# A change to a kernel

A Trainium2 kernel in raw Bass. Each change is traced through the code before it is run; then its result is given, and at the end why.

## The inputs

From the reference program:

~~~python
D_MODEL = 1024
BATCH = 1
SEQ = 256
DEPTH = 2
PLE_DIM = 256
D_FF = 2816
D_RNN = D_MODEL
RNN_BLOCKS = 16
RNN_BW = D_RNN // RNN_BLOCKS
CONV_W = 4
RG_C = 8.0
N_HEADS = 8
HEAD_DIM = 128
D_ATTN = N_HEADS * HEAD_DIM
Q_BLOCK = 128
N_IN = 2 * D_RNN + 3 * D_ATTN + N_HEADS + 2 * D_MODEL
EPS = 1e-6
GRID_W = 64
CTX_LEN = 256
CONV_WIDTH = 31
CONV_PAD = (CONV_WIDTH - 1) // 2
N_Q_HEADS = 16
N_KV_HEADS = 4
HEAD_DIM_2 = 64
WINDOW = 128
BLOCK = 128
ROPE_BASE = 10000.0
NORM_EPS = 1e-6
N_MOD = 9
N_CONV_LAYERS = (DEPTH + 1) // 2
N_ATTN_LAYERS = DEPTH // 2
Q_DIM = N_Q_HEADS * HEAD_DIM_2
KV_DIM = N_KV_HEADS * HEAD_DIM_2
_drawn_inputs = setup_inputs
def setup_inputs(seed=0):
    out = dict(first_inputs(seed))
    for name, value in second_inputs(seed + 1).items():
        if name != "x":
            out[name + "_2"] = value
    return out
def setup_inputs(seed=0):
    import zlib
    import numpy as np
    out = dict(_drawn_inputs(seed))
    spreads = {}
    factors = {'merge_b': 8.0,
     'rg_ba': 24.613,
     'rg_bx': 8.0,
     'q_norm': 5.802,
     'k_norm': 6.455,
     'ple_norm': 4.62,
     'ple_b_gate': 8.0,
     'conv_pw1_b_2': 8.0,
     'conv_dw_b_2': 5.441,
     'conv_ln_g_2': 2.688,
     'conv_ln_b_2': 7.131,
     'conv_pw2_b_2': 4.57,
     'attn_sink_2': 8.0}
    for name, (base, spread) in spreads.items():
        noise = np.random.default_rng([zlib.crc32(name.encode()), seed]).standard_normal(out[name].shape)
        drawn = base * np.exp(spread * noise) if base else spread * noise
        out[name] = __import__('jax').numpy.asarray(drawn.astype(out[name].dtype))
    for name, factor in factors.items():
        out[name] = (out[name] * factor).astype(out[name].dtype)
    return out
~~~

## The kernel

This version passes the check below. Parts that the changes do not touch are left out, as marked.

~~~python
import numpy as np
import concourse.bass as bass
from concourse import mybir
F32 = mybir.dt.float32
F32R = mybir.dt.float32r
ALU = mybir.AluOpType
ACT = mybir.ActivationFunctionType
AX_X = mybir.AxisListType.X
P = 128
T = 256
D = 1024
C = D // P
DEPTH = 2
# ... lines 14 to 33 left out
FFN_UNITS = 34
K_MIX, K_FFN2, K_PLE, K_LAYER = FFN_UNITS, FFN_UNITS + 40, 2 * FFN_UNITS + 40, 2 * FFN_UNITS + 48
K_SECOND = DEPTH * K_LAYER
K2_CONV, K2_PW2 = K_SECOND + FFN_UNITS, K_SECOND + FFN_UNITS + 8
K2_FFN2 = K2_PW2 + 4
K2_L1 = K2_FFN2 + FFN_UNITS
K2_KV = K2_L1 + FFN_UNITS
K2_Q, K2_WO, K2_FFN4 = K2_KV + 2, K2_KV + 6, K2_KV + 10
# ... lines 42 to 57 left out
BATCHES = batch_places()
PLACES = [k for places in BATCHES for k in places]
assert len(PLACES) == 2 * MOD_UNITS and PLACES == sorted(PLACES)
BATCH_AT = {places[0]: b for b, places in enumerate(BATCHES) if places[0] == places[-1]}
# ... lines 62 to 65 left out
SUM_AT = {places[-1]: b for b, places in SPREAD.items()}
P_TURN_AT, P_HIGH_AT, P_LOW_AT = ({l * K_LAYER + K_FFN2 + j: l for l in range(DEPTH)} for j in (26, 28, 29))
# ... lines 68 to 78 stand in the diff
RAW_OF_MOD = {i: r for r, (k, i) in enumerate(RING) if i is not None}
class Unit:
    def __init__(self, k):
        self.k = k
        self.par = k % 2
        self.raw = RAW_OF_UNIT.get(k, 0)
        self.slot = self.raw % 4
    def later(self, by):
# ... lines 87 to 94 stand in the diff
        for first in FFN_STARTS:
# ... lines 96 to 104 left out
    def lo_done(self, t):
        return 2 * self.k + t + 9
    def mm_done(self, t):
        return 2 * self.k + t + 9
    def banks_free(self):
        return self.k // 2 + 1
    def read_out(self):
        return self.k // 2 + 2
# ... lines 113 to 151 left out
    tok = np.arange(T)
    d = i % HD
    place = np.where((d // 32)[:, None] == 0, (tok // 64)[None, :], (tok % 64)[None, :]).astype(np.float32)
# ... lines 155 to 165 left out
def build(nc, A, out):
    off = [(nc.sbuf_base + 31) // 32 * 32]
    def sb(name, shape, dt=F32, at=None):
        size = 4 * int(np.prod(shape[1:]))
        where = off[0] if at is None else at
        if at is None:
            off[0] += (size + 31) // 32 * 32
        return nc.alloc_sbuf_tensor_at(name, shape, dt, offset=where)
# ... lines 174 to 181 stand in the diff
        hl_ctx_at = off[0] - 4 * C * T
        edges = sb("edges", [P, 7 * P], at=hl_ctx_at)
        fh_at = off[0]
        Fh = sb("Fh", [P, 2, C, T], F32R)
        fl_at = off[0]
        Fl = sb("Fl", [P, 2, C, T], F32R)
# ... lines 188 to 201 left out
        wh = sb("wh", [P, 2, C, 256], F32R)
        wl = sb("wl", [P, 2, C, 256], F32R)
# ... lines 204 to 212 left out
        Pp = sb("Pp", [P, 2, 512])
# ... lines 214 to 218 left out
        par = sb("par", [P, PAR_TILES, P])
# ... lines 220 to 261 left out
        ps = ctx.enter_context(nc.psum_tensor("ps", [P, 8, 512], F32))
        def sem(name):
            return ctx.enter_context(nc.semaphore(name))
        raw_full = [sem(f"raw_full{i}") for i in range(4)]
        hi_done, lo_done, mm_done = sem("hi_done"), sem("lo_done"), sem("mm_done")
        banks_free = [sem(f"banks_free{i}") for i in range(2)]
# ... lines 268 to 271 left out
        sqa_done, sqm_done = sem("sqa_done"), sem("sqm_done")
# ... lines 273 to 275 left out
        sq_done, ss_done, std_done, hp_done, hh_done, h_done = (
            sem(n) for n in ("sq_done", "ss_done", "std_done", "hp_done", "hh_done", "h_done"))
# ... lines 278 to 284 left out
        qk_sq, qk_ss, qk_std = sem("qk_sq"), sem("qk_ss"), sem("qk_std")
        f_mm, f_in, f_abs = sem("f_mm"), sem("f_in"), sem("f_abs")
        y_done, yh_done, ya_done = sem("y_done"), sem("yh_done"), sem("ya_done")
        wfh_done, wfs_there, low_there, rq_there, dneg_there, bc_done, qkn_done, s_done, nmax_done, exp_done, pn_done, tr_done, pt_done, pv_done, oh_done, \
            o_done = (sem(n) for n in ("wfh_done", "wfs_there", "low_there", "rq_there", "dneg_there", "bc_done", "qkn_done", "s_done", "nmax_done", "exp_done",
                                       "pn_done", "tr_done", "pt_done", "pv_done", "oh_done", "o_done"))
        r_done = sem("r_done")
# ... lines 292 to 298 stand in the diff
        shifted_in = [sem(f"shifted_in{i}") for i in range(2)]
        shifted_in_act = [sem(f"shifted_in_act{i}") for i in range(2)]
        cv_done, mu_mm, cen_done, csq_done, var_mm, mean_there, var_there, mb_done, cstd_done, z_done, zt_done, zp_done, zh_done, z_there = (
            sem(n) for n in ("cv_done", "mu_mm", "cen_done", "csq_done", "var_mm", "mean_there", "var_there", "mb_done", "cstd_done",
# ... lines 303 to 318 left out
        def twice(ap):
# ... lines 320 to 325 stand in the diff
            return w[:, 0:kc_n, P * t:P * t + P]
        def sums_at(b):
            return sums_of[list(SPREAD).index(b) % 2]
        def squares_of(i, n, roomy=False, on_pe=False):
            if n == T:
                return Tt[:, i % 2 if on_pe else min(i, 1), :].rearrange("p (s t n) -> p s t n", s=1, t=2)
            if roomy and i in (1, 2):
                return Gb[:, 4 * (i - 1):4 * i, :].rearrange("p (s t) n -> p s t n", s=2)
            return (Pp if i == 0 else Tt)[:].rearrange("p s (t n) -> p s t n", t=2)
# ... lines 335 to 354 left out
        def _(sp):
# ... lines 356 to 382 left out
            def wait_for_slot(u):
# ... lines 384 to 386 left out
                if i is None:
                    sp.wait_ge(lo_done, Unit(k).lo_done(1))
                elif i in ADDED:
                    sp.wait_ge(mod_added, ADDED[i] + 1)
# ... lines 391 to 397 stand in the diff
                    rows = A["ada_w_2"][u.l].rearrange("(c p) n -> p c n", p=P)
# ... lines 399 to 409 left out
            def load_cols(u, w, col, kc=C, k0=0, before_member=None):
                rows = w.rearrange("(c p) n -> p c n", p=P)
                wait_for_slot(u)
                for h in (1, 0):
                    a, n = h * (kc // 2), kc // 2
                    sp.dma_start(raw[:, u.slot, a:a + n, :], rows[:, k0 + a:k0 + a + n, col:col + 256]) \
                        .then_inc(raw_full[u.slot], 16)
                load_members(u.k, before_member)
# ... lines 418 to 476 left out
            pw2 = A["conv_pw2_w_2"][0]
            def spread_taps(j):
                sp.wait_ge(u_done, j + 1)
                if j >= 2:
                    sp.wait_ge(dw_mm, j - 1)
                for g in range(2):
                    for r in range(QUAD):
                        sp.dma_start(shifted[32 * r:32 * r + 32, j % 2, g, :, :],
                                     upad[32 * g:32 * g + 32, j % 2, :, r:r + SHIFTED]).then_inc(shifted_in[j % 2], 16)
            for j in range(C):
                if j >= 6:
# ... lines 488 to 496 stand in the diff
            for i, j in enumerate((4, 5, 0, 1, 2, 3)):
                load_cols(Unit(K2_KV + i), A["attn_w_qkv_2"][0], 256 * j)
# ... lines 499 to 510 left out
        def _(pe):
            pe.sem_inc(mm_done, 8)
            pe.sem_inc(rg_mm, 1)
            pe.sem_inc(f_mm, 1)
            def keep_busy(b, n):
                for _ in range(n):
# ... lines 517 to 529 stand in the diff
                    for kc in range(kc_n):
# ... lines 531 to 549 left out
            def part(buf, n, s=0):
                if n == T:
                    return lambda kc: buf[:, s, kc, :]
                return lambda kc: buf[:, 0:2, kc, :]
            def h_ready(norm):
                return lambda kc: pe.wait_ge(h_done, norm * C + (kc + 1))
            def sum_rows(b, ap, n, start, stop):
                for g in range(4):
                    mm = nc.tensor.matmul(ps[32 * g:32 * g + 32, b, 0:n // 4], ones[:, 0:32], quarter(ap, g, n),
# ... lines 559 to 569 stand in the diff
            def sum_squares(norm, i):
                pe.wait_ge(sq_done, norm * 4 + (i + 1))
# ... lines 572 to 581 left out
            def modulation(b, ms):
                for m in ms:
                    u = ModUnit(b, m)
                    if m == 0:
                        if b == 0:
                            pe.wait_ge(c_there, 1)
                        else:
                            pe.wait_ge(mod_kept, b)
                    pe.wait_ge(raw_full[u.slot], u.raw_full())
                    for kc in range(C):
                        j = kc % 4
                        mm = nc.tensor.matmul(ps[32 * j:32 * j + 32, 5, 0:256],
                                              cs[:, kc, 2 * (BATCH - 1 - m):2 * (BATCH - 1 - m) + 32], raw[:, u.slot, kc, :],
                                              start=(m == 0 and kc < 4), stop=(m == BATCH - 1 and kc >= 4))
                    mm.then_inc(mod_mm, 1)
# ... lines 597 to 605 left out
            def turn_modulation(b):
                pe.wait_ge(mod_copied, b + 1)
                if b >= 1:
                    pe.wait_ge(mod_kept, b)
                for t in range(2):
                    mm = nc.tensor.matmul(ps[:, 5, T + 2 * BATCH * t:T + 2 * BATCH * (t + 1)],
                                          mod_rows[:, P * t:P * (t + 1)], co[:, CO_SUM:CO_SUM + 2 * BATCH],
                                          start=True, stop=True)
# ... lines 614 to 626 stand in the diff
                    mm = nc.tensor.transpose(ps[:, 7, i * P:(i + 1) * P], ptok[:, i % 2, (i // 2) * P:(i // 2 + 1) * P],
# ... lines 628 to 642 left out
            def ffn(k, fi, hn, n, after, next_stage=None, norm=None):
# ... lines 644 to 650 stand in the diff
                                linear(u, part(uh, n, 1), part(ul, n, 1), n, ready=u_ready(norm), together=False,
                                       between=norm_between(0, 12, 15))
                            else:
# ... lines 654 to 662 stand in the diff
                                pe.wait_ge(f_done, done + (kc + 1))
# ... lines 664 to 669 stand in the diff
                            turn_patch(P_TURN_AT[u.k])
# ... lines 671 to 877 left out
            keep_busy(6, 5)
            sums(9, False, 512)
# ... lines 880 to 886 stand in the diff
            def place_taps():
                for g in range(4):
                    for r in range(QUAD):
                        taps = par_taps[:, 0:8 * QUAD * QUADS].rearrange("p (q r c) -> p q r c", r=QUAD, c=C)[:, :, r, :]
                        mm = nc.tensor.matmul(ps[32 * r:32 * r + 32, 6, QUADS * C * g:QUADS * C * (g + 1)]
                                              .rearrange("p (q c) -> p q c", c=C),
                                              ident[:, 32 * g:32 * g + 32], taps, start=True, stop=True)
                mm.then_inc(taps4_mm, 1)
# ... lines 895 to 914 left out
            def moments(j):
                pe.wait_ge(cen_done if j < 2 else cv_done, j + 1)
                sum_rows(6, QK[:, :, j, :], 512, j == 0, j == C - 1)
# ... lines 918 to 926 stand in the diff
# ... lines 927 to 943 left out
            turn_modulation(BATCH_AT[K2_PW2])
# ... lines 945 to 952 stand in the diff
            pe.wait_ge(ro_in, 16)
            def rotate(i, src):
                ue = Unit(K2_KV if i == 0 else K2_Q + i - 1)
                pe.wait_ge(banks_free[ue.par], ue.read_out())
                if i >= 2:
                    pe.wait_ge(rot_done, i - 1)
                nc.tensor.matmul(two(ps[:, rot_bank(i), :]), ro[:, RO_ROT:RO_ROT + P], src, start=True, stop=True) \
# ... lines 960 to 980 stand in the diff
                    rotate(j, q_tiles(j - 1))
                linear(Unit(K2_Q + j), part(Hh, T), part(Hl, T), T, between={C: rotate_last} if j >= 1 else {})
# ... lines 983 to 1002 left out
            def turn_probs2(v):
                pe.wait_ge(pn2_done, v + 1)
                if v >= 1:
                    pe.wait_ge(pt2_done, v)
                for e in range(2):
                    for kb in range(4):
                        mm = nc.tensor.transpose(ps[:, 4 + e, kb * P:(kb + 1) * P], probs2[v % 2][e][:, kb * P:(kb + 1) * P],
                                                 ident)
                mm.then_inc(tr2_done, 1)
# ... lines 1012 to 1024 left out
            for back in (1, 2):
                ue = Unit(K2_WO - back)
                pe.wait_ge(banks_free[ue.par], ue.read_out())
            for i in range(-1, STEPS):
                if i + 1 < STEPS:
# ... lines 1030 to 1039 stand in the diff
                pe.wait_ge(e2_done, STEPS)
# ... lines 1041 to 1044 left out
                head_values2(STEPS - 1)
# ... lines 1046 to 1051 stand in the diff
                for b in range(2):
                    for i in range(4):
                        kc = 4 * b + i
                        pe.wait_ge(final_done, kc + 1)
                        mm = nc.tensor.transpose(ps[:, 2 * n + b, i * P:(i + 1) * P],
                                                 Xx[:, kc, n * P:(n + 1) * P], ident)
# ... lines 1058 to 1065 stand in the diff
                act.wait_ge(mm_done, u.split_free(t))
                n = u.depth()
                nc.scalar.activation(tile_of(wh[:, u.par], t, n), tile_of(raw[:, u.slot], t, n), ACT.Copy) \
                    .then_inc(hi_done, 1)
            def copy_modulation(b):
                act.wait_ge(mod_mm, BATCH * (b + 1))
                if b >= 1:
                    act.wait_ge(mod_turned, b)
                nc.scalar.activation(mod_rows, ps[:, 5, 0:T], ACT.Copy).then_inc(mod_copied, 1)
            def tanh_table():
                nc.scalar.activation(eps[:, 1:2], eps[:, 0:1], ACT.Tanh)
            def root_table():
                nc.scalar.activation(eps[:, 1:2], eps[:, 0:1], ACT.Sqrt)
# ... lines 1079 to 1081 left out
            def squares(norm_i, i, n, u=None, roomy=False):
                if i == 3:
                    root_table()
                if u is not None:
                    act.wait_ge(banks_free[u.par], u.read_out())
                on_pe = summed_on_pe(norm_i)
                if i >= 2 and on_pe:
                    act.wait_ge(sqm_done, 3 * norm_i + (i - 1))
                elif i >= 2 and not roomy:
                    act.wait_ge(sqa_done, 2 * (norm_i - 4 * DEPTH - 1) + (i - 1))
                dst = squares_of(i, n, roomy, on_pe)
# ... lines 1093 to 1098 stand in the diff
                    kc = 2 * i + t
                    ins = nc.scalar.activation(uh[:, 1, kc, :], Xx[:, kc, :], ACT.Copy, scale=gain(kc))
# ... lines 1101 to 1111 left out
            def deferred_norm(norm_i):
# ... lines 1113 to 1117 left out
                nc.scalar.activation(inverse_root(norm_i), ps[:, 4, 0:T], ACT.Copy).then_inc(r_there, 1)
            def norm(norm_i, n, with_h=None, shift=None, after=None):
                batch = BATCH_AT[after] if after else None
                act.wait_ge(ss_done, norm_i + 1)
                nc.scalar.activation(Rr[:, 0:n // 4], ps[:, 4, 0:n // 4], ACT.Sqrt, bias=eps[:, 0:1], scale=1.0 / D) \
                    .then_inc(std_done, 1)
# ... lines 1124 to 1144 stand in the diff
                        if u.k == 4:
# ... lines 1146 to 1161 left out
                        elif kind == "G":
                            act.wait_ge(mm_done, u.mm_done(0))
# ... lines 1164 to 1170 stand in the diff
                        if kind == "G":
                            act.wait_ge(banks_free[u.par], u.read_out())
                            dst = Fh[:, 0, i, :] if n == T else Fh[:, 0:2, i, :]
                            src = Pp[:, u.par, 0:n] if n == T else two(Pp[:, u.par, :])
                            nc.scalar.activation(dst, src, ACT.Copy).then_inc(fh_done, 1)
# ... lines 1176 to 1190 left out
            for l in range(DEPTH):
# ... lines 1192 to 1322 left out
                for j in range(4):
# ... lines 1324 to 1334 left out
                    u = u.later(1)
# ... lines 1336 to 1347 stand in the diff
            act.wait_ge(turned_out, 8)
# ... lines 1349 to 1386 left out
            for kc in range(C):
# ... lines 1388 to 1390 left out
                nc.scalar.activation(two(Tt[:, kc % 2, :]), QK[:, :, kc, :], ACT.Tanh, scale=tiny[:, kc:kc + 1],
                                     bias=tiny[:, 8 + kc:9 + kc])
                nc.scalar.activation(two(scaled[:, kc % 4, :]), QK[:, :, kc, :], ACT.Identity,
                                     scale=par[:, 2, R_LNG + kc:R_LNG + kc + 1],
                                     bias=par[:, 2, R_LNB + kc:R_LNB + kc + 1]).then_inc(zt_done, 1)
# ... lines 1396 to 1407 stand in the diff
            norm(11, 512, 4, shift(0, 2), after=K2_FFN2)
# ... lines 1409 to 1460 left out
        def _(dve):
            dve.sem_inc(lo_done, 8)
            dve.sem_inc(banks_free[0], 1)
            dve.sem_inc(banks_free[1], 1)
# ... lines 1465 to 1472 stand in the diff
                V.tensor_tensor(tile_of(wl[:, u.par], t, n), tile_of(raw[:, u.slot], t, n),
                                tile_of(wh[:, u.par], t, n).bitcast(F32), ALU.subtract).then_inc(lo_done, 1)
# ... lines 1475 to 1497 left out
                    .then_inc(p_there, 1)
# ... lines 1499 to 1530 stand in the diff
                    stt(S1[:, i, :, s], MOD[:, l, (3 * i + 1) * C:(3 * i + 2) * C, s], 1.0, par[:, 2, r:r + C],
# ... lines 1532 to 1535 left out
            def keep_modulation(b):
# ... lines 1537 to 1567 left out
            def ffn(k, fi, n, after, gate=None, norm=None):
                for g, units in groups_of(k):
                    for j, (kind, i, u) in enumerate(units):
# ... lines 1571 to 1576 left out
                        if u.k in P_LOW_AT:
# ... lines 1578 to 1583 stand in the diff
                            keep_modulation(0)
                        adding = ADD_AT.get(u.k)
                        last = g == 2 and kind == "O"
# ... lines 1587 to 1622 left out
                        elif gate is None:
                            dve.wait_ge(mm_done, u.mm_done(1))
                            x = Xx[:, 2 * i:2 * i + 2, :]
                            stt(x, pair(u), 0.25, x, ALU.mult, ALU.add).then_inc(banks_free[u.par], 1)
                            if last and i == 3 and deferred(after):
                                unscaled_low(after, i - 1)
                                unscaled_low(after, i)
# ... lines 1630 to 1637 stand in the diff
                            if n == T:
                                o, p, h = Fl[:, 0, i, :], Pp[:, u.par, 0:n], Fh[:, 0, i, :]
# ... lines 1640 to 1651 stand in the diff
                dve.drain()
# ... lines 1653 to 1727 left out
            for l in range(DEPTH):
# ... lines 1729 to 1935 left out
                for j in range(4):
# ... lines 1937 to 1943 left out
                    dve.wait_ge(mm_done, u.mm_done(1))
# ... lines 1945 to 1947 left out
                    stt(x, two(Ss[:]), 0.5, x, ALU.mult, ALU.add).then_inc(banks_free[u.par], 1)
                    if l == 0 and j >= 1:
# ... lines 1950 to 1957 stand in the diff
                return lambda kc, s: G1[:, i, kc, s:s + 1]
            def shift(l, i):
                return lambda kc, s: MOD[:, l, (3 * i) * C + kc, s:s + 1]
# ... lines 1961 to 1967 left out
# ... lines 1968 to 1974 stand in the diff
            V.tensor_scalar(par[:, 4, 0:PAR_ROWS[4]], par[:, 4, 0:PAR_ROWS[4]], 0.5, None, ALU.mult)
# ... lines 1976 to 1982 stand in the diff
# ... lines 1983 to 2003 left out
# ... lines 2004 to 2009 stand in the diff
                    dve.wait_ge(shifted_in_act[j % 2], 8 * 16 * (j // 2))
                pb = upad[:, u.par]
                stt(pb[:, :, PAD:PAD + T], two(Tt[:, u.par, :]), 1.0, two(Ss[:]), ALU.add, ALU.mult).then_inc(u_done, 1)
# ... lines 2013 to 2017 left out
                for tap in range(QUAD * PE_QUADS[j], TAPS):
                    i = tap - QUAD * PE_QUADS[j]
                    w = par[:, 3 + tap // 16, (tap % 16) * 8 + j:(tap % 16) * 8 + j + 1]
                    acc, src = two(Pp[:, i % 2, :]), pb[:, :, tap:tap + T]
# ... lines 2022 to 2066 left out
            for kc in range(C):
# ... lines 2068 to 2075 left out
                    z_low(kc - 1)
# ... lines 2077 to 2098 stand in the diff
            def rotated(i, tiles):
# ... lines 2100 to 2107 left out
            dve.wait_ge(mm_done, u.mm_done(1))
            V.tensor_copy(kraw, ps[:, 2 * u.par:2 * u.par + 2, :]).then_inc(banks_free[u.par], 1)
# ... lines 2110 to 2112 left out
            dve.wait_ge(mm_done, u.mm_done(1))
# ... lines 2114 to 2119 stand in the diff
                lo(u.later(2), 0)
                if j >= 1:
                    rotated(j, Qb[:, 2 * (j - 1):2 * j, :])
                else:
                    dve.wait_ge(mm_done, Unit(K2_Q).mm_done(0))
# ... lines 2125 to 2166 left out
            for j in range(4):
                u = Unit(K2_WO + j)
# ... lines 2169 to 2178 stand in the diff
                stt(Xx[:, kc, :], Xx[:, kc, :], par[:, 2, R_FING + kc:R_FING + kc + 1], ps[:, 4, 0:T], ALU.mult, ALU.mult) \
# ... lines 2180 to 2197 left out
~~~

## The check

Each version is built for the chip and then run in the instruction-level simulator with its race detector on. The run must end, and the outputs must be finite and agree with the reference within bounds. A version can fail by a data race, a semaphore race, a deadlock, NaN or inf, wrong values, a read of memory that it has not written, or a refusal by the build. The simulator fills memory that was never written with NaN and refuses most reads of bytes that still belong to an earlier tile.

## Change 1, to the kernel above

~~~diff
--- before.py
+++ after.py
@@ -68,11 +68,13 @@
 COPY_AT = {places[-1] + 1: b for b, places in SPREAD.items()}
 TURN_AT = {places[-1] + 2: b for b, places in SPREAD.items()}
 KEEP_AT = {places[-1] + 3: b for b, places in SPREAD.items()}
+LOADED_AFTER = [k + (b in BATCH_AT.values() and m > 0) for b, places in enumerate(BATCHES) for m, k in enumerate(places)]
+assert LOADED_AFTER == sorted(LOADED_AFTER)
 def ring_order():
     out = []
     for k in range(K2_END):
         out.append((k, None))
-        out += [(None, i) for i, place in enumerate(PLACES) if place == k]
+        out += [(None, i) for i, place in enumerate(LOADED_AFTER) if place == k]
     return out
 RING = ring_order()
 RAW_OF_UNIT = {k: r for r, (k, i) in enumerate(RING) if i is None}
@@ -87,8 +89,6 @@
         return Unit(self.k + by)
     def last(self):
         return self.k >= K2_END
-    def held(self):
-        return self.k - 1 in BATCH_AT
     def depth(self):
         if self.k < K_SECOND and self.k % K_LAYER >= K_PLE:
             return C if (self.k % K_LAYER - K_PLE) % 2 == 0 else PLE // P
@@ -174,8 +174,8 @@
     from contextlib import ExitStack
     ctx = ExitStack()
     with ctx:
-        Xx = sb("Xx", [P, C, T])
-        Xc = sb("Xc", [P, C, T])
+        XX = sb("XX", [P, 2, C, T])
+        Xx, Xc = XX[:, 0], XX[:, 1]
         Hh = sb("Hh", [P, 2, C, T], F32R)
         hh_ctx_at = off[0] - 4 * C * T
         Hl = sb("Hl", [P, 2, C, T], F32R)
@@ -292,7 +292,7 @@
         mp_done, mh_done, m_done = sem("mp_done"), sem("mh_done"), sem("m_done")
         p_in, p_turned, pth_done, p_there = (
             sem(n) for n in ("p_in", "p_turned", "pth_done", "p_there"))
-        mod_added = sem("mod_added")
+        mod_added, half_added, sqh_done = sem("mod_added"), sem("half_added"), sem("sqh_done")
         mod_mm, mod_copied, mod_turned, mod_kept, ro_in = (
             sem(n) for n in ("mod_mm", "mod_copied", "mod_turned", "mod_kept", "ro_in"))
         u_done, taps4_mm, blocks_there, dw_mm = (sem(n) for n in ("u_done", "taps4_mm", "blocks_there", "dw_mm"))
@@ -320,6 +320,8 @@
             return ap.rearrange("p (s n) -> p s n", s=1).to_broadcast([P, 2, ap.shape[1]])
         def conv_bank(j):
             return 0 if j == C - 1 else 4 + j % 2
+        def parts_before(hn):
+            return 2 * C * (min(hn, 7) - DEPTH)
         def number(norm):
             return norm + 2 if isinstance(norm, int) and norm > 10 else norm + 1
         def tile_of(w, t, kc_n=C):
@@ -391,7 +393,7 @@
                 else:
                     sp.wait_ge(mod_mm, i + 1)
             def load_members(k, before_member=None):
-                for m, i in enumerate(i for i, place in enumerate(PLACES) if place == k):
+                for m, i in enumerate(i for i, place in enumerate(LOADED_AFTER) if place == k):
                     if before_member:
                         before_member(m)
                     u = ModUnit(i // BATCH, i % BATCH)
@@ -488,9 +490,13 @@
                     spread_taps(j - 6)
                 load_pair(Unit(K2_CONV + j), pw1[:, :, :, P * j:P * j + P])
             spread_taps(2)
-            load_cols(Unit(K2_PW2), pw2, 0, before_member=lambda m: spread_taps(3 + m))
-            spread_taps(7)
-            for j in range(1, 4):
+            load_cols(Unit(K2_PW2), pw2, 0, before_member=lambda m: spread_taps(3))
+            def before_members(m):
+                spread_taps(4 + m)
+                if m == 2:
+                    spread_taps(7)
+            load_cols(Unit(K2_PW2 + 1), pw2, 256, before_member=before_members)
+            for j in range(2, 4):
                 load_cols(Unit(K2_PW2 + j), pw2, 256 * j)
             load_ffn(K2_FFN2, A["ffn2_wi_2"][0], A["ffn2_wo_2"][0])
             load_ffn(K2_L1, A["ffn1_wi_2"][1], A["ffn1_wo_2"][1])
@@ -517,13 +523,47 @@
                     nc.tensor.matmul(ps[:, b, 0:P], ident, ident, start=True, stop=True)
             def out_of(u, t, n):
                 return bank(u, t, n) if n == T else two(bank(u, t))
+            def three_products(u, xh, xl, n, kc, t, kc_n=C):
+                w = slice(P * t, P * t + P)
+                o = out_of(u, t, n)
+                nc.tensor.matmul(o, wh[:, u.par, kc, w], xh(kc), start=(kc == 0), stop=False)
+                nc.tensor.matmul(o, wh[:, u.par, kc, w], xl(kc), start=False, stop=False)
+                return nc.tensor.matmul(o, wl[:, u.par, kc, w], xh(kc), start=False, stop=(kc == kc_n - 1))
+            def value_products(u, kc):
+                for t in range(4):
+                    tok = slice((t % 2) * P, (t % 2) * P + P)
+                    o = ps[:, 2 * u.par + t // 2, (t % 2) * T:(t % 2 + 1) * T]
+                    nc.tensor.matmul(o, Hh[:, t // 2, kc, tok], wh[:, u.par, kc, :], start=(kc == 0 and t % 2 == 0), stop=False,
+                                     skip_group_check=True)
+                    nc.tensor.matmul(o, Hl[:, t // 2, kc, tok], wh[:, u.par, kc, :], start=False, stop=False,
+                                     skip_group_check=True)
+                    mm = nc.tensor.matmul(o, Hh[:, t // 2, kc, tok], wl[:, u.par, kc, :], start=False, stop=(kc == C - 1),
+                                          skip_group_check=True)
+                if kc == C - 1:
+                    mm.then_inc(mm_done, 2)
+            def two_units(u, xh, xl, n, ready, behind, after_first=None, second=None):
+                v = u.later(1)
+                def chunk(w, kc):
+                    for t in range(2):
+                        mm = three_products(w, xh, xl, n, kc, t)
+                        if kc == C - 1:
+                            mm.then_inc(mm_done, 1)
+                pe.wait_ge(lo_done, u.lo_done(1))
+                pe.wait_ge(banks_free[u.par], u.banks_free())
+                for kc in range(C + behind):
+                    if kc < C:
+                        ready(kc)
+                        chunk(u, kc)
+                    if kc == C - 1 and after_first is not None:
+                        after_first()
+                    if kc == behind:
+                        pe.wait_ge(lo_done, v.lo_done(1))
+                        pe.wait_ge(banks_free[v.par], v.banks_free())
+                    if kc >= behind:
+                        (second or chunk)(v, kc - behind)
             def linear(u, xh, xl, n, kc_n=C, ready=None, tiles=(0, 1), together=True, between={}):
                 def products(kc, t):
-                    w = slice(P * t, P * t + P)
-                    o = out_of(u, t, n)
-                    nc.tensor.matmul(o, wh[:, u.par, kc, w], xh(kc), start=(kc == 0), stop=False)
-                    nc.tensor.matmul(o, wh[:, u.par, kc, w], xl(kc), start=False, stop=False)
-                    return nc.tensor.matmul(o, wl[:, u.par, kc, w], xh(kc), start=False, stop=(kc == kc_n - 1))
+                    return three_products(u, xh, xl, n, kc, t, kc_n)
                 if ready is not None and len(tiles) == 2 and together:
                     pe.wait_ge(lo_done, u.lo_done(1))
                     pe.wait_ge(banks_free[u.par], u.banks_free())
@@ -559,11 +599,13 @@
                                           start=start, stop=stop)
                 return mm
             def sums(norm, last, n):
-                if last:
-                    pe.wait_ge(sq_done, norm * 4 + 4)
-                else:
+                if not last:
                     pe.wait_ge(sqa_done, 2 * (norm - 4 * DEPTH - 1) + 2)
                 for t in range(2):
+                    if last and t == 0 and norm > 4 * DEPTH + 1:
+                        pe.wait_ge(sqh_done, norm - 4 * DEPTH - 1)
+                    elif last:
+                        pe.wait_ge(sq_done, norm * 4 + 4)
                     mm = sum_rows(4, squares_of(3 if last else 0, n)[:, :, t], n, not last and t == 0, last and t == 1)
                 if last:
                     mm.then_inc(ss_done, 1)
@@ -614,13 +656,13 @@
                 mm.then_inc(mod_turned, 1)
             def norm_sums(norm, n, after):
                 b = BATCH_AT[after]
-                modulation(b, (0, 1))
+                modulation(b, (1,))
                 sums(norm, False, n)
                 sums(norm, True, n)
-                modulation(b, (2, 3))
+                modulation(b, (2,))
                 spread_roots(4, number(norm), n)
-                turn_modulation(b)
-                keep_busy(6, 11 if n > T else 5)
+                modulation(b, (3,))
+                keep_busy(6, 5)
             def turn_patch(l):
                 pe.wait_ge(p_in, l * 16 + 16)
                 for i in range(4):
@@ -644,7 +686,11 @@
                 for g, units in groups_of(k):
                     held = GROUPS[g]
                     for j, (kind, i, u) in enumerate(units):
-                        if kind == "G" and norm is not None:
+                        if kind == "G" and norm is None and g == 0 and i < 2:
+                            if i == 0:
+                                two_units(u, part(Hh, n), part(Hl, n), n, h_ready(hn), 2)
+                                turn_modulation(BATCH_AT[k])
+                        elif kind == "G" and norm is not None:
                             uh, ul = unscaled(norm)
                             first = g == 0 and i == 0
                             if first and norm == 0:
@@ -654,9 +700,7 @@
                                 linear(u, part(uh, n, 1), part(ul, n, 1), n, ready=u_ready(norm) if first else None,
                                        between=norm_between(norm) if first else {})
                         elif kind == "G":
-                            if u.k == K2_FFN4 + 1:
-                                keep_busy(6, 8)
-                            linear(u, part(Hh, n), part(Hl, n), n, ready=h_ready(hn) if i == 0 else None)
+                            linear(u, part(Hh, n), part(Hl, n), n)
                         else:
                             done = fi * FC + g * 8
                             def ready(kc, done=done):
@@ -664,6 +708,8 @@
                             linear(u, part(Fh, n), part(Fl, n), n, held, ready if i == 0 else None)
                         if g == 2 and kind == "O" and i >= 1 and summed_on_pe(after):
                             sum_squares(after, i - 1)
+                        if g == 2 and (kind, i) == ("O", 2) and next_stage in BATCH_AT:
+                            modulation(BATCH_AT[next_stage], (0,))
                         if u.k == 1:
                             turn_params()
                         if u.k in P_TURN_AT:
@@ -880,7 +926,6 @@
             sums(9, True, 512)
             keep_busy(6, 5)
             spread_roots(4, 10, 512)
-            turn_modulation(b)
             keep_busy(6, 9)
             pe.wait_ge(turned_out, 8)
             ffn(K_SECOND, 4, 2, 512, 10, K2_CONV)
@@ -918,9 +963,11 @@
                 pe.wait_ge(csq_done, j + 1)
                 sum_rows(7, two(conv_sq[:, j % 2, :]), 512, j == 0, j == C - 1).then_inc(var_mm, 1)
             for j in range(C):
-                linear(Unit(K2_CONV + j), part(Hh, 512), part(Hl, 512), 512, ready=h_ready(3) if j == 0 else None)
                 if j == 0:
-                    place_taps()
+                    two_units(Unit(K2_CONV), part(Hh, 512), part(Hl, 512), 512, h_ready(3), 2, after_first=place_taps)
+                    turn_modulation(BATCH_AT[K2_CONV])
+                elif j >= 2:
+                    linear(Unit(K2_CONV + j), part(Hh, 512), part(Hl, 512), 512)
                 if j == 2:
                     first_mean()
                 if j >= 1:
@@ -945,8 +992,10 @@
             def z_ready(kc):
                 pe.wait_ge(z_there, kc + 1)
             keep_busy(1, 31)
-            for j in range(4):
-                linear(Unit(K2_PW2 + j), part(Fh, 512), part(Fl, 512), 512, ready=z_ready if j == 0 else None)
+            two_units(Unit(K2_PW2), part(Fh, 512), part(Fl, 512), 512, z_ready, 1)
+            linear(Unit(K2_PW2 + 2), part(Fh, 512), part(Fl, 512), 512)
+            modulation(BATCH_AT[K2_FFN2], (0,))
+            linear(Unit(K2_PW2 + 3), part(Fh, 512), part(Fl, 512), 512)
             norm_sums(11, 512, K2_FFN2)
             ffn(K2_FFN2, 5, 4, 512, 12, K2_L1)
             ffn(K2_L1, 6, 5, 512, 13, K2_KV)
@@ -960,21 +1009,8 @@
                     .then_inc(rot_mm, 1)
             def q_tiles(i):
                 return Qb[:, 2 * i:2 * i + 2, :]
-            u = Unit(K2_KV)
-            linear(u, part(Hh, 512), part(Hl, 512), 512, ready=h_ready(6))
-            u = u.later(1)
-            keep_busy(6, 8)
-            pe.wait_ge(lo_done, u.lo_done(1))
-            pe.wait_ge(banks_free[u.par], u.banks_free())
-            for t in range(4):
-                tok = slice((t % 2) * P, (t % 2) * P + P)
-                o = ps[:, 2 * u.par + t // 2, (t % 2) * T:(t % 2 + 1) * T]
-                for kc in range(C):
-                    nc.tensor.matmul(o, Hh[:, t // 2, kc, tok], wh[:, u.par, kc, :], start=(kc == 0), stop=False)
-                    nc.tensor.matmul(o, Hl[:, t // 2, kc, tok], wh[:, u.par, kc, :], start=False, stop=False)
-                    mm = nc.tensor.matmul(o, Hh[:, t // 2, kc, tok], wl[:, u.par, kc, :], start=False,
-                                          stop=(kc == C - 1))
-            mm.then_inc(mm_done, 2)
+            two_units(Unit(K2_KV), part(Hh, 512), part(Hl, 512), 512, h_ready(6), 2, second=value_products)
+            turn_modulation(BATCH_AT[K2_KV])
             rotate(0, kraw[:, :, 0:T])
             for j in range(4):
                 def rotate_last(j=j):
@@ -1030,10 +1066,10 @@
                     scores2(i + 1)
                 if i == -1:
                     rotate(4, q_tiles(3))
+                if i >= 1:
+                    turn_probs2(i - 1)
                 if i >= 2:
                     head_values2(i - 2)
-                if i >= 1:
-                    turn_probs2(i - 1)
             def o2_ready(kc):
                 pe.wait_ge(o2_done, kc + 1)
             def values_before_last():
@@ -1046,6 +1082,8 @@
             for j in range(4):
                 linear(Unit(K2_WO + j), part(Fh, T), part(Fl, T), T, ready=o2_ready if j == 0 else None,
                        between={0: values_before_last, 3: last_turn, 6: last_values} if j == 0 else {})
+                if j == 2:
+                    modulation(BATCH_AT[K2_FFN4], (0,))
             norm_sums(14, T, K2_FFN4)
             ffn(K2_FFN4, 7, 7, T, 15)
             for n in range(2):
@@ -1058,8 +1096,8 @@
                     mm.then_inc(out_mm, 1)
         @block.scalar
         def _(act):
-            def hi(u, t, late=False):
-                if u.last() or (u.held() and not late):
+            def hi(u, t):
+                if u.last():
                     return
                 if t == 0:
                     act.wait_ge(raw_full[u.slot], u.raw_full())
@@ -1093,6 +1131,18 @@
                 for s in reversed(range(n // T)):
                     ins = nc.scalar.activation(dst[:, s], (Xx, Xc)[s][:, 2 * i:2 * i + 2, :], ACT.Square)
                 ins.then_inc(sq_done, 1)
+            def last_squares(norm_i, n, u):
+                root_table()
+                dst = squares_of(3, n)
+                for t in range(2):
+                    if t == 0:
+                        act.wait_ge(half_added, norm_i - 4 * DEPTH - 1)
+                        act.wait_ge(sqa_done, 2 * (norm_i - 4 * DEPTH - 1) + 2)
+                    else:
+                        hi(u.later(2), 1)
+                        act.wait_ge(banks_free[u.par], u.read_out())
+                    nc.scalar.activation(dst[:, :, t], XX[:, 0:n // T, 6 + t, :], ACT.Square) \
+                        .then_inc(sq_done if t else sqh_done, 1)
             def unscaled_high(norm_i, i):
                 uh, gain = unscaled(norm_i)[0], gain_of(norm_i)
                 for t in range(2):
@@ -1124,21 +1174,13 @@
                 if with_h is None:
                     tanh_table()
                     return
-                if batch is not None:
-                    copy_modulation(batch)
                 for kc in range(C):
-                    act.wait_ge(hp_done, (with_h - DEPTH) * C + (kc + 1))
                     for s in range(n // T):
+                        act.wait_ge(hp_done, parts_before(with_h) + n // T * kc + s + 1)
                         src = Pp[:, kc % 2, s * T:(s + 1) * T]
-                        if shift is None:
-                            ins = nc.scalar.activation(Hh[:, s, kc, :], src, ACT.Copy)
-                        else:
-                            ins = nc.scalar.activation(Hh[:, s, kc, :], src, ACT.Identity, bias=shift(kc, s))
-                    ins.then_inc(hh_done, 1)
+                        nc.scalar.activation(Hh[:, s, kc, :], src, ACT.Identity, bias=shift(kc, s)).then_inc(hh_done, 1)
+                copy_modulation(batch)
                 tanh_table()
-                if after:
-                    hi(Unit(after + 1), 0, True)
-                    hi(Unit(after + 1), 1, True)
             def ffn(k, fi, n, after, norm=None):
                 for g, units in groups_of(k):
                     for j, (kind, i, u) in enumerate(units):
@@ -1164,7 +1206,8 @@
                             nc.scalar.activation(Tt[:, u.par, 0:n], bank(u, 0, n), ACT.Tanh, scale=0.5) \
                                 .then_inc(tanh_done, 1)
                         if g == 2 and (kind, i) == ("O", 3):
-                            squares(after, i, n, u)
+                            last_squares(after, n, u)
+                            continue
                         hi(u.later(2), 1)
                         if g == 2 and kind == "O" and i < 3:
                             squares(after, i, n, u)
@@ -1336,12 +1379,15 @@
                     if l == 0:
                         last_add(4, j, u)
                         continue
-                    hi(u.later(2), 0)
-                    hi(u.later(2), 1)
+                    if j < 3:
+                        hi(u.later(2), 0)
+                        hi(u.later(2), 1)
                     squares(l * 4 + 4, j, T, u)
             def shift(l, i):
                 return lambda kc, s: MOD[:, l, (3 * i) * C + kc, s:s + 1]
             norm(8, T)
+            hi(Unit(K_SECOND + 1), 0)
+            hi(Unit(K_SECOND + 1), 1)
             for b in range(4):
                 act.wait_ge(turned, b + 6)
                 nc.scalar.activation(Xc[:, 2 * b:2 * b + 2, :], two(ps[:, b, :]), ACT.Copy).then_inc(turned_out, 1)
@@ -1396,12 +1442,13 @@
                 if kc >= 1:
                     z_high(kc - 1)
             z_high(C - 1)
-            hi(Unit(K2_PW2 + 1), 0, True)
-            hi(Unit(K2_PW2 + 1), 1, True)
             def adding_units(k, n, after):
                 for j in range(4):
                     u = Unit(k + j)
                     hi(u.later(2), 0)
+                    if j == 3:
+                        last_squares(after, n, u)
+                        continue
                     hi(u.later(2), 1)
                     squares(after, j, n, u)
             adding_units(K2_PW2, 512, 11)
@@ -1465,8 +1512,8 @@
             V = nc.vector
             def stt(o, in0, scalar, in1, op0, op1):
                 return V.scalar_tensor_tensor(out=o, in0=in0, scalar=scalar, in1=in1, op0=op0, op1=op1)
-            def lo(u, t, late=False):
-                if u.last() or (u.held() and not late):
+            def lo(u, t):
+                if u.last():
                     return
                 dve.wait_ge(hi_done, u.hi_done(t))
                 n = u.depth()
@@ -1499,32 +1546,24 @@
             def deferred_norm(norm_i):
                 dve.wait_ge(std_done, norm_i + 1)
                 V.reciprocal(Rr[:, 0:T // 4], Rr[:, 0:T // 4]).then_inc(rs_done, 1)
-            def norm(norm_i, n, hn, gain, shift=None, after=None):
+            def norm(norm_i, n, hn, gain, shift):
                 rms(norm_i, n)
                 def product(kc):
                     for s in range(n // T):
                         x = (Xx, Xc)[s]
-                        ins = stt(Pp[:, kc % 2, s * T:(s + 1) * T], x[:, kc, :], gain(kc, s), ps[:, 4, s * T:(s + 1) * T],
-                                  ALU.mult, ALU.mult)
-                    ins.then_inc(hp_done, 1)
+                        stt(Pp[:, kc % 2, s * T:(s + 1) * T], x[:, kc, :], gain(kc, s), ps[:, 4, s * T:(s + 1) * T],
+                            ALU.mult, ALU.mult).then_inc(hp_done, 1)
                 product(0)
                 product(1)
                 for kc in range(C):
-                    dve.wait_ge(hh_done, (hn - DEPTH) * C + (kc + 1))
                     for s in range(n // T):
+                        dve.wait_ge(hh_done, parts_before(hn) + n // T * kc + s + 1)
                         p, h = Pp[:, kc % 2, s * T:(s + 1) * T], Hh[:, s, kc, :].bitcast(F32)
-                        if shift is None:
-                            ins = V.tensor_tensor(Hl[:, s, kc, :], p, h, ALU.subtract)
-                        else:
-                            ins = stt(Hl[:, s, kc, :], p, shift(kc, s), h, ALU.add, ALU.subtract)
+                        ins = stt(Hl[:, s, kc, :], p, shift(kc, s), h, ALU.add, ALU.subtract)
                     ins.then_inc(h_done, 1)
                     if kc + 2 < C:
                         dve.drain()
                         product(kc + 2)
-                if after:
-                    keep_modulation(BATCH_AT[after])
-                    lo(Unit(after + 1), 0, True)
-                    lo(Unit(after + 1), 1, True)
             def scale_const(l, i):
                 r = R_NORM + (3 * l + i) * C
                 for s in range(2):
@@ -1578,6 +1617,8 @@
                             patch_low(P_LOW_AT[u.k])
                         if u.k in KEEP_AT:
                             keep_modulation(KEEP_AT[u.k])
+                        if u.k == k + 2 and k in BATCH_AT:
+                            keep_modulation(BATCH_AT[k])
                         if u.k in LAM_AT:
                             lam_step(*LAM_AT[u.k])
                         if u.k == K_LAYER + 1:
@@ -1630,8 +1671,7 @@
                         else:
                             if adding:
                                 add_modulation(*adding)
-                            dve.wait_ge(mm_done, u.mm_done(1))
-                            add_gated(u, i, n, gate)
+                            add_gated(u, i, n, gate, last and i == 3)
                         lo(u.later(2), 1)
                         if kind == "G":
                             dve.wait_ge(fh_done, done + (i + 1))
@@ -1640,12 +1680,16 @@
                             else:
                                 o, p, h = Fl[:, 0:2, i, :], two(Pp[:, u.par, :]), Fh[:, 0:2, i, :]
                             V.tensor_tensor(o, p, h.bitcast(F32), ALU.subtract).then_inc(f_done, 1)
-            def add_gated(u, i, n, gate):
+            def add_gated(u, i, n, gate, halves=False):
                 for t in range(2):
                     kc = 2 * i + t
+                    if halves or t == 0:
+                        dve.wait_ge(mm_done, u.mm_done(t if halves else 1))
                     for s in range(n // T):
                         x = (Xx, Xc)[s][:, kc, :]
                         ins = stt(x, ps[:, 2 * u.par + t, s * T:(s + 1) * T], gate(kc, s), x, ALU.mult, ALU.add)
+                    if halves and t == 0:
+                        ins.then_inc(half_added, 1)
                 ins.then_inc(banks_free[u.par], 1)
             def log1p_ratio(o, e, acc):
                 V.tensor_scalar(acc, e, 2.0, None, ALU.add)
@@ -1950,8 +1994,9 @@
                         unscaled_low(4, j - 1)
                     if l == 0 and j == 3:
                         unscaled_low(4, j)
-                    lo(u.later(2), 0)
-                    lo(u.later(2), 1)
+                    if (l, j) != (1, 3):
+                        lo(u.later(2), 0)
+                        lo(u.later(2), 1)
             def gain(i):
                 return lambda kc, s: S1[:, i, kc, s:s + 1]
             def gate(i):
@@ -1968,7 +2013,9 @@
             for i in (1, 2):
                 add_squares(9, i, 512, roomy=True)
                 dve.drain()
-            norm(9, 512, 2, gain(0), shift(0, 0), K_SECOND)
+            lo(Unit(K_SECOND + 1), 0)
+            lo(Unit(K_SECOND + 1), 1)
+            norm(9, 512, 2, gain(0), shift(0, 0))
             V.tensor_scalar(tiny[:, 40:48], par[:, 2, R_PW1B + C:R_PW1B + 2 * C], 0.5, None, ALU.mult)
             V.tensor_scalar(tiny[:, 0:16], par[:, 2, R_LNG:R_LNG + 16], 0.5, None, ALU.mult)
             V.tensor_scalar(par[:, 3, :], par[:, 3, :], 0.5, None, ALU.mult)
@@ -1976,7 +2023,7 @@
             V.memset(upad[:], 0.0)
             dve.drain()
             ffn(K_SECOND, 4, 512, 10, gate(0))
-            norm(10, 512, 3, gain(1), shift(0, 1), K2_CONV)
+            norm(10, 512, 3, gain(1), shift(0, 1))
             def add_tap_sums(j):
                 dve.wait_ge(dw_mm, j + 1)
                 V.tensor_tensor(QK[:, :, j, :], QK[:, :, j, :], two(ps[:, conv_bank(j), :]), ALU.add).then_inc(cv_done, 1)
@@ -2004,6 +2051,8 @@
             for j in range(C):
                 u = Unit(K2_CONV + j)
                 lo(u.later(2), 0)
+                if j == 1:
+                    keep_modulation(BATCH_AT[K2_CONV])
                 dve.wait_ge(banks_free[u.par], u.read_out())
                 if j >= 2:
                     dve.wait_ge(shifted_in[j % 2], 8 * 16 * (j // 2))
@@ -2077,22 +2126,19 @@
                 dve.drain()
             z_low(C - 1)
             keep_modulation(BATCH_AT[K2_PW2])
-            for t in range(2):
-                lo(Unit(K2_PW2 + 1), t, True)
             dve.drain()
             for j in range(4):
                 u = Unit(K2_PW2 + j)
                 lo(u.later(2), 0)
                 if j >= 2:
                     add_squares(11, j - 1, 512)
-                dve.wait_ge(mm_done, u.mm_done(1))
-                add_gated(u, j, 512, gate(1))
+                add_gated(u, j, 512, gate(1), j == 3)
                 lo(u.later(2), 1)
-            norm(11, 512, 4, gain(2), shift(0, 2), K2_FFN2)
+            norm(11, 512, 4, gain(2), shift(0, 2))
             ffn(K2_FFN2, 5, 512, 12, gate(2))
-            norm(12, 512, 5, gain(0), shift(1, 0), K2_L1)
+            norm(12, 512, 5, gain(0), shift(1, 0))
             ffn(K2_L1, 6, 512, 13, gate(0))
-            norm(13, 512, 6, gain(1), shift(1, 1), K2_KV)
+            norm(13, 512, 6, gain(1), shift(1, 1))
             cos, sin = ro[:, RO_COS:RO_COS + T], ro[:, RO_SIN:RO_SIN + T]
             def both(ap):
                 return ap.rearrange("p (s n) -> p s n", s=1).to_broadcast([P, 2, T])
@@ -2114,6 +2160,7 @@
             V.tensor_copy(v2, ps[:, 2 * u.par:2 * u.par + 2, :].rearrange("p b (t d) -> p (b t) d", t=2)) \
                 .then_inc(banks_free[u.par], 1)
             lo(u.later(2), 1)
+            keep_modulation(BATCH_AT[K2_KV])
             rotated(0, kraw[:, :, 0:T])
             for j in range(4):
                 u = Unit(K2_Q + j)
@@ -2169,10 +2216,9 @@
                 lo(u.later(2), 0)
                 if j >= 2:
                     add_squares(14, j - 1, T)
-                dve.wait_ge(mm_done, u.mm_done(1))
-                add_gated(u, j, T, gate(1))
+                add_gated(u, j, T, gate(1), j == 3)
                 lo(u.later(2), 1)
-            norm(14, T, 7, gain(2), shift(1, 2), K2_FFN4)
+            norm(14, T, 7, gain(2), shift(1, 2))
             ffn(K2_FFN4, 7, T, 15, gate(2))
             rms(15, T)
             for kc in range(C):
~~~

### Trace

1. Hunks in order.
- LOADED_AFTER: members m=1..3 of a one-place batch load after unit k+1, and m=0 after unit k. This alters ring slots.
- `held` goes, so unit k+1 is split without delay.
- XX [P,2,C,T] replaces Xx and Xc, which become views of it.
- New semaphores half_added and sqh_done; new parts_before.
- SP: load_members uses LOADED_AFTER; spread_taps 4..7 move behind unit K2_PW2+1.
- PE: three_products, value_products and two_units; sums waits sqh_done for its first half; norm_sums runs members 1, 2, 3; member 0 and turn_modulation move (bank 5); the conv, PW2, KV and WO calls follow; turn_probs2 and head_values2 swap.
- ACT: last_squares; hh_done counts per s; copy_modulation follows the Hh loop; hi(K_SECOND+1) moves.
- DVE: hp_done counts per s; keep_modulation moves; add_gated is halved; lo(K_SECOND+1) moves.

2. Ring slots. Around a stage k such as K2_CONV the order is k-3, k-2, k-1, k, m0, k+1, m1, m2, m3, k+2. With four slots, m0 reuses k-3's, k+1 reuses k-2's, m1 reuses k-1's, m2 reuses k's, m3 reuses m0's and k+2 reuses k+1's. The waits are lo_done of k-3, k-2, k-1 and k, then `sp.wait_ge(mod_mm, i + 1)` for m0, then lo_done of k+1. At K2_CONV PE runs m0 after unit k-2, before unit k-1. Loading m0 asks only for splits up to k-3 plus earlier loads, so there is no cycle. Unit k+1 is split during k-1; its load asks for lo_done(k-2), and its hi waits mm_done through split_free. That also ends.

3. Back-to-back stages: K_LAYER is 116, K_SECOND 232, K2_CONV 266, K2_PW2 274, K2_FFN2 278. From 274 the ring is 274, m0, 275, m1, m2, m3, 276, 277, 278, m0'. Loading 277 waits for m1's matmul, 278 for m2's and m0' for m3's. All come in norm preparation before PW2's products, and m0' is consumed after unit 276. This closes.

4. Taps on SP. The order is now spread 3, m0, unit 275, spread 4, m1, spread 5, m2, spread 6, spread 7, m3. Unit 275 waits lo_done of unit 272 (conv j=6), which DVE does in iteration 4; m1 waits for 273 (iteration 5) and m2 for 274 (iteration 6). So spread(j), for j = 4 to 6, now follows a split from iteration j, where it followed iteration j-1 before. Does iteration j need spread(j) before that split? DVE's printed wait is `dve.wait_ge(shifted_in[j % 2], 8 * 16 * (j // 2))`: at j=4 it is 256, two spreads of that parity, namely 0 and 2. At j=6 it is 384, spreads 0, 2 and 4. Spread 7 stands before m3's wait on PE. The place of add_tap_sums is left out; the printed waits show no cycle.

5. two_units. Units u and v have opposite parity, so banks 2*par and 2*par+1 differ. With behind=2: trips 0 and 1 run u alone; trip 2 waits lo_done and banks_free for v, then runs v's kc 0; trip 7 runs u's kc 7, whose two increments go to mm_done; trips 8 and 9 end v. mm_done rises in unit order. For n=T each tile t has its own bank, as `ps[:, 2 * u.par + t, s * T:(s + 1) * T]` in add_gated shows, so start on t=1 does not clear t=0's bits.

6. value_products puts two open groups in one bank: t=0 in columns 0..255 and t=1 in 256..511. The Trainium skill on PSUM says a second starting matmul in the same bank × quadrant clears the first group's bits. Here only t=0 (and t=2 in the next bank) starts at kc=0; t=1's first product finds its columns' bits clear and overwrites, then adds. This is the skill's permitted idiom with disjoint columns. Values hold.

7. Norm counts. Per stage hp_done and hh_done rise by 16 at n=512. parts_before(2)=0, (3)=16, and (7)=80; stage 7 at n=256 waits 81..88. ACT waits 2*kc+s+1, and DVE waits the same on hh_done before reading Hh. product(kc+2) rewrites Pp[kc%2] only after both waits, so ACT's read is over. h_done still rises once per kc.

8. last_squares. For norm 10 the half_added target is 1, for 15 it is 6; DVE increments it once per final O unit, PW2 and WO included. DVE's first half waits mm_done(0) and never ACT's second half. ACT then squares row 6, does hi(u+2,1), waits banks_free and squares row 7. DVE's lo(u+2,1) stands after add_gated, so there is no cycle. sqa_done 2*(norm-9)+2 comes from add_squares before add_gated. The shapes match: dst[:, :, t] is [P,2,256], or [P,1,256] at n=T, against XX[:, 0:n // T, 6 + t, :]. PE reads the first half after sqh_done and the second after sq_done. For norm 9, the guard keeps the old wait.

9. Could the early ffn (norms below 9) reach last_squares? Its half_added target would be negative. PE's `turn_modulation(BATCH_AT[k])` shows an ffn without a norm belongs to the second part. The early ACT branch at lines 1146 to 1161 is left out.

10. Moved splits. hi(K_SECOND+1) follows norm(8), lo precedes norm(9), and both are skipped at (l=1, j=3). The order of hi_done and lo_done stays: K_SECOND first, then K_SECOND+1.

11. Bank 5. PE runs modulation 3, ACT copies after its h loop, PE turns after two_units, and DVE keeps at unit k+2. PE's h products need h_done, which does not wait for the copy, so no wait is circular. The next m0 waits mod_kept ≥ b. In the conv, dw for j=1 writes bank 5: it needs spread 1, hence u_done 2, issued on DVE after keep_modulation at j==1. At WO the transposes into bank 5 are followed by last_values in unit 0, before m0 after j==2. rotate(0) could meet the KV keep if its bank were 5; rot_bank is left out.

12. PW2 as two_units with behind=1: unit 275 writes banks 2 and 3 while later z chunks are still formed; before, all z came first. banks_free orders the conv's readers. Which banks hold the broadcast mean and root is left out, so no collision is shown.

13. Swap in attention: turn_probs2(i-1) waits pn2_done ≥ i and pt2_done ≥ i-1. The copy for i-2 may need values up to i-3, and those ran one trip earlier. A cycle would need pn2 for i-1 to stand behind the output of i-2 on its engine; those lines are left out.

14. XX: both views have the old shapes, and the total space is unchanged. Every new name is written before its first read.

15. Weighing: no printed line fails. The riskiest new access is the second open group in value_products, closed by `start=(kc == 0 and t % 2 == 0)`. What remains open is the rotation bank, the z broadcast banks and the attention swap. The forecast is a pass.

Verdict before the run: it passes the check (chance of passing: 69 in 100).

### Result

The version passed the check. It also gave the right result on a Trainium2 chip.

## Why change 1 passed

A near version failed with a data race:

~~~text
RaceCondition: Single-core race (core 0)
READ(XX_49) without proper synchronization with prior op WRITE(Xx_50) which is DVE instruction #1989, but this READ is only synchronized with DVE instructions through #1988.
Prior Instruction I-31509 : DVE TensorScalarPtr wait:S[mm_done]>=539 out=[dt.float32@Xx_50_set+1536:[[2048, 128], [1, 256]]] in=[dt.float32@ps_set+1024:[[4096, 128], [1, 256]], dt.float32@G1_93_set+12:[[48, 128], [1, 1]], dt.float32@Xx_50_set+1536:[[2048, 128], [1, 256]]] op0=AluOpType.mult reverse0=False op1=AluOpType.add reverse1=False apply_transpose=False is_tensor_scalar_addr=False is_scalar_tensor_tensor=True is_tensor_tensor_scan=False negate_second_output=False 
[cut]
~~~

From that version to this one (the hunks that bear on the fault; 2 others are left out):

~~~diff
--- before.py
+++ after.py
@@ -175,7 +175,6 @@
     ctx = ExitStack()
     with ctx:
-        XX = sb("XX", [P, 2, C, T], at=off[0])
-        Xx = sb("Xx", [P, C, T])
-        Xc = sb("Xc", [P, C, T])
+        XX = sb("XX", [P, 2, C, T])
+        Xx, Xc = XX[:, 0], XX[:, 1]
         Hh = sb("Hh", [P, 2, C, T], F32R)
         hh_ctx_at = off[0] - 4 * C * T
@@ -1673,5 +1672,5 @@
                             if adding:
                                 add_modulation(*adding)
-                            add_gated(u, i, n, gate)
+                            add_gated(u, i, n, gate, last and i == 3)
                         lo(u.later(2), 1)
                         if kind == "G":
@@ -1682,13 +1681,13 @@
                                 o, p, h = Fl[:, 0:2, i, :], two(Pp[:, u.par, :]), Fh[:, 0:2, i, :]
                             V.tensor_tensor(o, p, h.bitcast(F32), ALU.subtract).then_inc(f_done, 1)
-            def add_gated(u, i, n, gate):
+            def add_gated(u, i, n, gate, halves=False):
                 for t in range(2):
                     kc = 2 * i + t
-                    if i == 3 or t == 0:
-                        dve.wait_ge(mm_done, u.mm_done(t if i == 3 else 1))
+                    if halves or t == 0:
+                        dve.wait_ge(mm_done, u.mm_done(t if halves else 1))
                     for s in range(n // T):
                         x = (Xx, Xc)[s][:, kc, :]
                         ins = stt(x, ps[:, 2 * u.par + t, s * T:(s + 1) * T], gate(kc, s), x, ALU.mult, ALU.add)
-                    if i == 3 and t == 0:
+                    if halves and t == 0:
                         ins.then_inc(half_added, 1)
                 ins.then_inc(banks_free[u.par], 1)
~~~

The easiest place to break is the half-way signal from DVE to ACT. `last_squares` waits `half_added` for `norm_i - 4 * DEPTH - 1`, one count per norm: 1 for norm 10, 6 for norm 15. The call `add_gated(u, i, n, gate, last and i == 3)` with `if halves and t == 0` gives that single increment, because `last` needs `g == 2`. The calls for PW2 and WO pass `j == 3`.

The near version tested `if i == 3 and t == 0`. An ffn has three groups, each with an O unit of i = 3, so groups 0 and 1 had already raised `half_added` to 2 before the last unit. The wait for 1 was then met early.

The message fits. `mm_done` 539 is `2 * self.k + t + 9` with k = 265, t = 0, the last unit of `ffn(K_SECOND, ...)`. Offset 1536 is 6 × 256, row 6. ACT likely is the reader, in its first-half Square; the message names only a READ of `XX_49`, ordered through #1988, likely by `sqa_done`.

The rule comes from the code: a counted wait does not cover the increments beyond its count. The overlapping allocation of `XX` explains the two names. It likely is not the cause, as the detector compared them across names.

The trace in hindsight. The forecast was right. Step 8 decided it: `half_added` rises once per last O unit, so targets 1 to 6 match the six norms 10 to 15. It did not quote `last and i == 3`, the line that makes that so, and step 15 ranked the shared bank of `value_products` as riskier. The start flags there do close it.

Steps 3, 9, 11, 12 and 13 lean in part on left-out lines: where PW2's members 1 to 3 run, the early ACT branch, the rotation bank, the z broadcast banks and the attention outputs. The pass shows no fault on these paths in the simulator, and the chip run gave right values, though without naming a protecting line.

To carry over. When a new semaphore signals part of a unit from a helper called in several groups, count its increments per stage over every group and call, and compare with the waiter's target. An index test without the group test lets an earlier group meet the wait.
